# A change to a kernel

A Trainium2 kernel in Tile. Each change is traced through the code before it is run; then its result is given, and at the end why.

## The inputs

From the reference program:

~~~python
D_MODEL = 1024
BATCH = 1
SEQ = 512
DEPTH = 1
CHUNK = 64
Q_BLOCK = 128
N_MEM = 256
EPS = 1e-6
GLA_HEADS = 4
GLA_DK = D_MODEL // 16
GLA_DV = D_MODEL // 8
GLA_LOWRANK = 16
GLA_TAU = 16.0
FOX_HEADS = 8
FOX_DH = D_MODEL // 16
MEM_HEADS = 4
MEM_DH = D_MODEL // 8
D_FF = 4 * D_MODEL
N_BRANCH = 3
GLA_K = GLA_HEADS * GLA_DK
GLA_V = GLA_HEADS * GLA_DV
FOX_W = FOX_HEADS * FOX_DH
MEM_W = MEM_HEADS * MEM_DH
PROJ_SIZES = (GLA_K, GLA_K, GLA_V, GLA_V, GLA_LOWRANK, FOX_W, FOX_W, FOX_W, FOX_HEADS, MEM_W, N_BRANCH * D_MODEL)
D_IN = 2 * GLA_K + 2 * GLA_V + GLA_LOWRANK + 3 * FOX_W + FOX_HEADS + MEM_W + N_BRANCH * D_MODEL
kernel_name = "hybrid_gla_fox_memory_gated_block"
_drawn_inputs = setup_inputs
def setup_inputs(seed: int = 0) -> dict:
    key = jax.random.key(seed)
    ks = jax.random.split(key, 20)
    f32 = jnp.float32
    def nrm(k, shape, fan_in):
        return jax.random.normal(k, shape, f32) * (fan_in ** -0.5)
    def gain(k, shape):
        return 1.0 + 0.02 * jax.random.normal(k, shape, f32)
    L = DEPTH
    return {
        "x": jax.random.normal(ks[0], (BATCH, SEQ, D_MODEL), f32),
        "mem": jax.random.normal(ks[1], (BATCH, N_MEM, D_MODEL), f32),
        "g_mix": gain(ks[2], (L, D_MODEL)),
        "w_in": nrm(ks[3], (L, D_MODEL, D_IN), D_MODEL),
        "w_alpha_up": nrm(ks[4], (L, GLA_LOWRANK, GLA_K), GLA_LOWRANK),
        "b_alpha": 0.02 * jax.random.normal(ks[5], (L, GLA_K), f32),
        "b_forget": jax.random.uniform(ks[6], (L, FOX_HEADS), f32, 1.0, 5.0),
        "g_gla_head": gain(ks[7], (L, GLA_HEADS, GLA_DV)),
        "g_mem": gain(ks[8], (L, D_MODEL)),
        "w_mem_kv": nrm(ks[9], (L, D_MODEL, 2 * MEM_W), D_MODEL),
        "w_gla_o": nrm(ks[10], (L, GLA_V, D_MODEL), GLA_V),
        "w_fox_o": nrm(ks[11], (L, FOX_W, D_MODEL), FOX_W),
        "w_mem_o": nrm(ks[12], (L, MEM_W, D_MODEL), MEM_W),
        "w_out": nrm(ks[13], (L, D_MODEL, D_MODEL), D_MODEL),
        "g_ffn": gain(ks[14], (L, D_MODEL)),
        "w_ff1": nrm(ks[15], (L, D_MODEL, D_FF), D_MODEL),
        "w_ff2": nrm(ks[16], (L, D_FF, D_MODEL), D_FF),
        "g_final": gain(ks[17], (D_MODEL,)),
    }
def setup_inputs(seed=0):
    import zlib
    import numpy as np
    out = dict(_drawn_inputs(seed))
    spreads = {}
    factors = {'g_mix': 3.76,
     'b_alpha': 8.0,
     'g_gla_head': 23.076,
     'g_mem': 8.0,
     'g_ffn': 11.998,
     'g_final': 8.231}
    for name, (base, spread) in spreads.items():
        noise = np.random.default_rng([zlib.crc32(name.encode()), seed]).standard_normal(out[name].shape)
        drawn = base * np.exp(spread * noise) if base else spread * noise
        out[name] = __import__('jax').numpy.asarray(drawn.astype(out[name].dtype))
    for name, factor in factors.items():
        out[name] = (out[name] * factor).astype(out[name].dtype)
    return out
~~~

## The kernel

This version passes the check below. Parts that the changes do not touch are left out, as marked.

~~~python
from contextlib import ExitStack
from functools import partial
from itertools import chain, islice
import concourse.bass as bass
import concourse.tile as tile
from concourse import mybir
from concourse._compat import with_exitstack
F32 = mybir.dt.float32
F32R = mybir.dt.float32r
U8 = mybir.dt.uint8
BF16 = mybir.dt.bfloat16
AF = mybir.ActivationFunctionType
ALU = mybir.AluOpType
AX = mybir.AxisListType
P = 128
D = 1024
S = 512
M = 256
KT = D // P
NT = S // P
NF = 32
EPS = 1e-6
NEG = -1e30
LINE = 128
OFF = {"gq": 0, "gk": 256, "gv": 512, "gg": 1024, "ga": 1536, "fq": 1552, "fk": 2064,
       "fv": 2576, "ff": 3088, "mq": 3096, "gate_gla": 3608, "gate_fox": 4632, "gate_mem": 5656}
def chunk_list():
# ... lines 28 to 37 left out
    L += [("N", "w_in", 2 * j, OFF["gv"]) for j in range(4)]
    for n, c in (("gg", 4), ("mq", 4)):
        L += [("T", "w_in", OFF[n] + P * j) for j in range(c)]
    for g, o in (("gate_fox", "w_fox_o"), ("gate_mem", "w_mem_o"), ("gate_gla", "w_gla_o")):
        for j in range(KT):
            L.append(("T", "w_in", OFF[g] + P * j))
            if j % 2 == 0:
                L.append(("O", o, j // 2))
# ... lines 46 to 52 left out
def hybrid_block(ctx, tc, chunks, wst, xT, memT, xN, cols, gffn, gfin, wup, cst, out):
    nc = tc.nc
    PSUM = bass.MemoryType.PSUM
    index = {c: i for i, c in enumerate(chunks)}
    uid = [0]
    def nm(s):
        uid[0] += 1
        return f"{s}_{uid[0]}"
    cp = ctx.enter_context(tc.tile_pool(name="const", bufs=1))
    wp = ctx.enter_context(tc.tile_pool(name="weights", bufs=3))
    pmm = ctx.enter_context(tc.tile_pool(name="pmm", bufs=4, space=PSUM))
    pa = ctx.enter_context(tc.tile_pool(name="pa", bufs=4, space=PSUM))
    dram = ctx.enter_context(tc.tile_pool(name="dram", bufs=1, space=bass.MemoryType.DRAM))
    def pool(name, side=None, bufs=1):
        return tc.tile_pool(name=name, bufs=bufs, side=side, reuse_waits="tile")
    def mmt(shape=None):
        return pmm.tile(shape or [P, 512], F32, tag="mm", name=nm("mm"))
    def at_(shape=None):
# ... lines 71 to 83 stand in the diff
    tsum = {(n, q): dram.tile([2, P, 1024], F32, name=f"T{n}_{q}") for q in range(1, 4) for n in (1, 2, 3, 4)}
    def sum_ops():
        for q in range(1, 4):
            for n, src, add in ((1, "11", 0), (3, "12", 0), (1, "12", 1), (3, "22", 1), (2, 1, 0), (2, "22", 1), (4, 2, 0),
                                (4, "21", 1)):
                i = index["F", q, 0, src] if isinstance(src, str) else None
                yield tsum[n, q], tsum[src, q] if i is None else wst[i:i + 2], add
    sums = sum_ops()
    chunk_n = [0]
    def next_sum(after):
        chunk_n[0] += 1
        op = next(sums, None) if chunk_n[0] > 8 and chunk_n[0] % 2 else None
        if op is not None:
            to, src, add_ = op
            if add_:
                d = nc.gpsimd.dma_start(to, src, accum_op=ALU.add, max_dma_last_dim=8192)
            else:
                d = nc.gpsimd.dma_start(to, src)
# ... lines 102 to 108 left out
    def split_w(raw):
        hi = wp.tile([P, 1024], F32R, tag="hi", name=nm("whi"))
        lo = wp.tile([P, 1024], F32R, tag="lo", name=nm("wlo"))
        cast = nc.scalar.copy(hi, raw)
        nc.vector.tensor_tensor(lo, raw, f(hi), op=ALU.subtract)
# ... lines 114 to 118 left out
        nc.tensor.matmul(ps, lh, rh, start=start, stop=False)
        nc.tensor.matmul(ps, lh, rl, start=False, stop=False)
        nc.tensor.matmul(ps, ll, rh, start=False, stop=stop)
    def gT(key, rhi, rlo, evac, n=S):
        hi, lo = (t.rearrange("p (k c) -> p k c", k=KT) for t in (get_w(key) if isinstance(key[0], str) else key))
        ps = mmt()
# ... lines 125 to 129 left out
    def gN(keys, lhs, nt, mk, evac, tail=1, get=None):
        pss = [mk() for _ in range(nt)]
        n = len(keys)
        steps = [[j] for j in range(n - tail)] + [list(range(n - tail, n))]
        for js in steps:
            ws = {j: [t.rearrange("p (k c) -> p k c", k=2) for t in (get or get_w)(keys[j])] for j in js}
            for t in range(nt):
                for j in js:
                    for kk in range(2):
                        k = 2 * j + kk
                        a, b = lhs(k, slice(t * P, (t + 1) * P))
                        mm3(pss[t], a, b, ws[j][0][:, kk, :], ws[j][1][:, kk, :], k == 0, k == 2 * n - 1)
                        if k == 2 * n - 1:
                            evac(t, pss[t])
                        yield
    def run(*gens):
# ... lines 146 to 159 stand in the diff
    def split(hi, lo, src):
        nc.scalar.copy(hi, src)
        return nc.vector.tensor_tensor(lo, src, f(hi), op=ALU.subtract).ins
    def sq_cols(pool_, src, n, k, accs, pool_ks, tag):
        e = 1 if k in pool_ks else 0
        eng = nc.gpsimd if e else nc.vector
        if accs[e] is None:
            accs[e] = pool_.tile([P, n], F32, tag=f"{tag}_acc{e}", name=nm("acc"))
            nc.scalar.activation(accs[e], src[:, k, :], AF.Square)
        else:
            sq = pool_.tile([P, n], F32, tag=f"{tag}_sq{e}", name=nm("sq"), bufs=2)
            nc.scalar.activation(sq, src[:, k, :], AF.Square)
            eng.tensor_tensor(accs[e], accs[e], sq, op=ALU.add)
    def rms_cols(pool_, accs, n):
        accs = [a for a in accs if a is not None]
        ps = at_()
        for t in range(n // P):
            for i, a in enumerate(accs):
                nc.tensor.matmul(ps[:, t:t + 1], a[:, t * P:(t + 1) * P], ones[:, 0:1], start=i == 0, stop=i == len(accs) - 1)
        return rsqrt(pool_, ps[:, :n // P], 1.0 / D, n // P)
    def rsqrt(pool_, ss, inv, n):
        ms = pool_.tile([P, n], F32, tag="ms", name=nm("ms"), bufs=2)
        r = pool_.tile([P, n], F32, tag="rr", name=nm("rr"), bufs=2)
        nc.vector.tensor_scalar(ms, ss, inv, EPS, op0=ALU.mult, op1=ALU.add)
        nc.gpsimd.tensor_tensor(r, ms, mhalf[:, :n], op=ALU.pow)
        return r
    def bcast_rows(pool_, r, n, rb):
        ps = at_()
        for t in range(n // P):
            dg = pool_.tile([P, P], F32, tag="dg", name=nm("dg"), bufs=2)
            nc.scalar.mul(dg, ident, r[:, t:t + 1])
            nc.tensor.matmul(ps[:, t * P:(t + 1) * P], ones, dg, start=True, stop=True)
        nc.scalar.copy(rb, ps[:, :n])
# ... lines 193 to 196 left out
    uhi = up.tile([P, KT, S], F32R, tag="uhi", name="uhi")
    ulo = up.tile([P, KT, S], F32R, tag="ulo", name="ulo")
# ... lines 199 to 202 left out
    gkT = [gp.tile([P, S], F32, name=f"gkT{j}") for j in range(2)]
    gqT = [gp.tile([P, S], F32, name=f"gqT{j}") for j in range(2)]
    gv = gp.tile([P, NT, 512], F32, name="gv")
    sg = [gp.tile([P, S], F32, name=f"sg{j}") for j in range(4)]
    ofh = [ofp.tile([P, S], F32R, name=f"ofh{j}") for j in range(4)]
    ofl = [ofp.tile([P, S], F32R, name=f"ofl{j}") for j in range(4)]
# ... lines 209 to 212 left out
    with pool("front") as fp:
        rmb = gv[:, 0, 0:M]
        rxb = fp.tile([P, S], F32, name="rxb")
        memr = fp.tile([P, KT, M], F32, name="memr")
        xr = fp.tile([P, KT, S], F32, name="xr")
        pre = {}
        def lead(key, n, i):
            if key not in pre:
                late = index[key] > 2
                pre[key] = [(fp if late else wp).tile([P, 1024], F32, tag="lead" if late else "raw", name=nm("raw"),
                                                      bufs=2 if late else 3)]
                pre[key] += [wp.tile([P, 1024], F32R, tag=g, name=nm(g)) for g in ("hi", "lo")]
            sl = slice(i * 1024 // n, (i + 1) * 1024 // n)
            raw, hi, lo = (t[:, sl] for t in pre[key])
            nc.sync.dma_start(raw, wst[index[key]][:, sl])
            nc.scalar.copy(hi, raw)
            nc.vector.tensor_tensor(lo, raw, f(hi), op=ALU.subtract)
# ... lines 230 to 235 left out
        ps = at_()
        for _ in range(12):
            nc.tensor.matmul(ps, wz[:, :P], wz, start=True, stop=True)
        nc.scalar.activation(warm, warm, AF.Exp)
        nc.sync.dma_start(cols_s, cols)
        macc, xacc = [None, None], [None, None]
        for j in range(4):
            nc.sync.dma_start(memr[:, 2 * j:2 * j + 2], memT[:, 2 * j:2 * j + 2])
            for k in (2 * j, 2 * j + 1):
                nc.scalar.mul(mxh[:, k, :], memr[:, k, :], gmem[:, k:k + 1])
                nc.vector.scalar_tensor_tensor(mxl[:, k, :], memr[:, k, :], gmem[:, k:k + 1], f(mxh[:, k, :]),
                                               op0=ALU.mult, op1=ALU.subtract)
                if k == 2 * j:
# ... lines 249 to 262 stand in the diff
        get_plain = get_w
        def get_first(key):
            return pre[key][1:] if key in pre else get_plain(key)
        get_w = get_first
        UP = (2, 5)
        def mk_evac(h):
            raw = mk_raw(h)
            nc.vector.tensor_tensor(raw, raw, rmb, op=ALU.mult)
            split(mkh[:, h, :], mkl[:, h, :], raw)
        def mk_raw(h):
            return gkT[h // 2][:, (h % 2) * M:(h % 2) * M + M]
        def mk_proj(h):
            run(gT(("T", "w_mem_kv", P * h), mxh, mxl, lambda ps: nc.scalar.copy(mk_raw(h), ps[:, :M]), n=M))
            for k in (2 * h, 2 * h + 1):
                sq_cols(fp, xr, S, k, xacc, (1, 2, 3), "x")
                if k in UP:
                    nc.scalar.mul(xr[:, k, :], xr[:, k, :], gmix[:, k:k + 1])
        def mv_evac(t, ps):
            nc.scalar.mul(gqT[t], ps, rm[:, t:t + 1])
        mk_proj(0)
        mk_proj(1)
        rm = rms_cols(fp, macc, M)
# ... lines 285 to 291 stand in the diff
        rx = rms_cols(fp, xacc, S)
        for _ in range(5):
            next(mv)
        bcast_rows(fp, rx, S, rxb)
        for k in range(KT):
            ut = fp.tile([P, S], F32, tag="ut", name=nm("ut"), bufs=3)
            if k in UP:
                nc.gpsimd.tensor_tensor(ut, xr[:, k, :], rxb, op=ALU.mult)
            else:
                nc.vector.scalar_tensor_tensor(ut, xr[:, k, :], gmix[:, k:k + 1], rxb, op0=ALU.mult, op1=ALU.mult)
            u_end = split(uhi[:, k, :], ulo[:, k, :], ut)
        run(mv)
        get_w = get_plain
        def mem_split():
            for h in range(4):
                mk_evac(h)
            for t in range(2):
                split(mvh[:, t, :], mvl[:, t, :], gqT[t])
    with pool("fox") as xp:
        gaT = xp.tile([P, S], F32, tag="tt", name="gaT")
        def low_rank():
# ... lines 313 to 315 left out
            nc.scalar.copy(both, raw)
            low = slice(64, P)
            nc.vector.tensor_tensor(w3[:, :, low], raw3[:, :, low], f(w3[:, :, low]), op=ALU.subtract)
# ... lines 319 to 334 left out
        def decay_logs():
            for t in range(NT):
                z = at_()[:, :264]
# ... lines 338 to 343 left out
            nc.vector.tensor_tensor(lf, lf, ab[:, :, 256:], op=ALU.subtract)
            nc.vector.tensor_tensor(la, la, ab[:, :, :256], op=ALU.subtract)
        def decay_sums():
            ps = at_()
# ... lines 348 to 358 left out
        def decay_rows():
            psT = at_()
            nc.tensor.transpose(psT[:32, :P], Fc.rearrange("p t h -> p (t h)"), ident)
            nc.scalar.mul(nF, psT[:32, :P], -1.0)
            for t, (i, j) in enumerate(SLOTS):
                src = nF[8 * t:8 * t + 8, :]
                for b in (i, j):
                    if b is not None:
                        nc.scalar.dma_start(dF[:, b, :], src)
        V = xp.tile([P, NT, 8, 64], F32, name="V")
        PT = [xp.tile([P, 1280], F32, name=f"PT{e}") for e in range(2)]
        Pts = [[xp.tile([P, P * (i + 1)], F32, name=f"P{e}{i}") for i in range(NT)] for e in range(2)]
        QK = {}
        half = [slice(64 * e, 64 * e + 64) for e in range(2)]
        def fox_pair(j):
            Q, K = QK[j] = [[xp.tile([P, S], F32R, tag=f"{a}{b}", name=nm(a), bufs=2) for b in "hl"] for a in "QK"]
            def q_evac(ps):
                nc.scalar.mul(Q[0], ps, 0.125)
                nc.vector.scalar_tensor_tensor(Q[1], ps, 0.125, f(Q[0]), op0=ALU.mult, op1=ALU.subtract)
            yield from proj(OFF["fq"] + P * j, q_evac)
            yield from proj(OFF["fk"] + P * j, lambda ps: split(*K, ps))
        live = {}
        def fox_rows(j):
            live["F", j] = []
            for e in range(2):
                h = 2 * j + e
                F = xp.tile([P, 8, P], F32, tag="nFb", name=nm("nFb"), bufs=4)
                nc.scalar.dma_start(F[:, :7, :], dF[h:h + 1, :7, :].to_broadcast([P, 7, P]))
                diag = F[:, 2:8, :].rearrange("p (a b) c -> p a b c", a=2)[:, :, 0:2, :]
                m = cmask.rearrange("p (a b c) -> p a b c", a=1, b=1).to_broadcast([P, 2, 2, P])
                nc.gpsimd.tensor_tensor(diag, diag, m, op=ALU.add)
                live["F", j].append(F)
            live["s", j] = [[xp.tile([P, NT], F32, tag=f"{n}{e}", name=nm(n), bufs=2) for n in ("mx", "rs", "ri")]
                            for e in range(2)]
        def fox_scores(j, i):
            (qh, ql), (kh, kl) = QK[j]
            n = P * (i + 1)
            w = max(n, 256)
            sl = slice(i * P, (i + 1) * P)
            pss = [at_() for _ in range(2)]
            for a, (q, k) in enumerate(((qh, kh), (qh, kl), (ql, kh))):
                for e in range(2):
                    nc.tensor.matmul(pss[e][:, :w], q[half[e], sl], k[half[e], :w], start=a == 0, stop=a == 2)
            for e in range(2):
                F, Pt, ps = live["F", j][e], Pts[e][i], pss[e]
                mx, rs, ri = live["s", j][e]
                shape = "p (a b c) -> p a b c"
                if i == 3:
                    x, y, z = F.rearrange("p (a b) c -> p a b c", a=2)[:, :, 0:2, :],                         ps.rearrange(shape, a=2, b=2), Pt.rearrange(shape, a=2, b=2)
                elif i == 1:
                    x, y, z = F[:, 0:6, :].rearrange("p (a b) c -> p a b c", a=2)[:, :, 0, :],                         ps[:, :n].rearrange("p (a c) -> p a c", a=2), Pt.rearrange("p (a c) -> p a c", a=2)
                else:
                    x = F[:, 0:3, :] if i else F[:, 6:7, :]
                    x, y, z = x.rearrange("p a c -> p (a c)"), ps[:, :n], Pt
                nc.vector.tensor_tensor_reduce(out=z, in0=y, in1=x, scale=-1.0, scalar=3e38,
                                               op0=ALU.add, op1=ALU.min, accum_out=mx[:, i:i + 1])
                nc.scalar.activation(Pt, Pt, AF.Exp, bias=mx[:, i:i + 1], scale=-1.0, accum_out=rs[:, i:i + 1])
            for e in range(2):
# ... lines 417 to 435 stand in the diff
                for e in range(2):
                    nc.tensor.matmul(po[half[e], kt * P:], V[:, kt, 2 * j + e, :], PT[e][:, c0:c0 + S - kt * P],
                                     start=kt == 0, stop=kt == 3, skip_group_check=True)
            split(ofh[j], ofl[j], po)
        def v_evac(t, ps):
            nc.scalar.copy(V[:, t, :, :].rearrange("p h d -> p (h d)"), ps)
        def gla_q(j):
            return proj(OFF["gq"] + P * j, lambda ps: nc.scalar.mul(gqT[j], ps, 0.125))
        def gla_k(j):
            return proj(OFF["gk"] + P * j, lambda ps: nc.scalar.copy(gkT[j], ps))
        def gla_g(j):
            def evac(ps):
                tt = xp.tile([P, S], F32, tag="tt", name=nm("tt"))
                nc.scalar.activation(tt, ps, AF.Tanh, scale=0.5)
                nc.vector.scalar_tensor_tensor(sg[j], tt, 1.0, ps, op0=ALU.add, op1=ALU.mult)
                nc.vector.tensor_scalar(sg[j], sg[j], ghead[:, j:j + 1], 0.5, op0=ALU.mult, op1=ALU.mult)
# ... lines 452 to 454 left out
        pair = fox_pair(0)
        with tc.issue_after(u_end):
            next(pair)
            mem_split()
        run(pair)
        decay_logs()
        fv = v_chunks(OFF["fv"], v_evac)
        run(islice(fv, 14))
        decay_sums()
        run(islice(fv, 2))
        decay_rows()
# ... lines 466 to 486 stand in the diff
    edge.tile([P, 112], F32, name="edge_pad")
    mp = mst.enter_context(pool("merge", side="right"))
    acc = [mp.tile([P, S], F32, name=f"acc{j}") for j in range(KT)]
    ogp = mst.enter_context(pool("ogla", side="right"))
    ogh = [ogp.tile([P, S], F32R, name=f"ogh{j}") for j in range(4)]
    ogl = [ogp.tile([P, S], F32R, name=f"ogl{j}") for j in range(4)]
    omst = ExitStack()
    omp = omst.enter_context(pool("omem", side="right"))
    omh = [omp.tile([P, S], F32R, name=f"omh{j}") for j in range(4)]
    oml = [omp.tile([P, S], F32R, name=f"oml{j}") for j in range(4)]
    def branch(gate, wo, oh, ol, n, last=None):
        cur = {}
        def gate_evac(ps):
            cur["th"] = th = mp.tile([P, S], F32, tag="th", name=nm("th"))
            nc.scalar.activation(th, ps, AF.Tanh, scale=0.5)
        for j in range(KT):
            yield from gT(("T", "w_in", OFF[gate] + P * j), uhi, ulo, gate_evac)
            th = cur["th"]
            if j % 2 == 0:
                ow = [t.rearrange("p (j k c) -> p j k c", j=2, k=4) for t in get_w(("O", wo, j // 2))]
            py = mmt()
            for k in range(4):
                mm3(py, ow[0][:, j % 2, k, :], ow[1][:, j % 2, k, :], oh[k], ol[k], k == 0, k == 3)
                if k < 3:
                    yield
            if n == 0:
                nc.vector.scalar_tensor_tensor(acc[j], th, 1.0, py, op0=ALU.add, op1=ALU.mult)
            else:
                nc.vector.scalar_tensor_tensor(th, th, 1.0, py, op0=ALU.add, op1=ALU.mult)
                nc.gpsimd.tensor_tensor(acc[j], acc[j], th, op=ALU.add)
            if last is not None:
                h, l = last
                nc.scalar.mul(h[:, j, :], acc[j], 0.5)
                nc.vector.scalar_tensor_tensor(l[:, j, :], acc[j], 0.5, f(h[:, j, :]), op0=ALU.mult, op1=ALU.subtract)
            yield
    with pool("mematt") as ap:
        sc = float(P) ** -0.5
        st = {}
        def mem_q(h):
            def evac(ps):
                st["q", h] = [ap.tile([P, S], F32R, tag=g, name=nm(g), bufs=2) for g in ("qh", "ql")]
                split(*st["q", h], ps)
            return proj(OFF["mq"] + P * h, evac)
        def mem_scores(h):
            qh, ql = st["q", h]
            mx = ap.tile([P, NT], F32, tag="mx", name=nm("mx"), bufs=2)
            rs = ap.tile([P, NT], F32, tag="rs", name=nm("rs"), bufs=2)
            ri = ap.tile([P, NT], F32, tag="ri", name=nm("ri"), bufs=2)
            if h == 0:
                ap.tile([P, LINE - 48], F32, name="stat_pad")
            Pm = st["p", h] = ap.tile([P, NT, M], F32, tag="Pm", name=nm("Pm"), bufs=2)
            for g in range(2):
                ps = at_([P, 2, M])
                for i in range(2):
                    sl = slice((2 * g + i) * P, (2 * g + i + 1) * P)
                    mm3(ps[:, i, :], qh[:, sl], ql[:, sl], mkh[:, h, :], mkl[:, h, :], True, True)
                m2 = mx[:, 2 * g:2 * g + 2]
                nc.vector.tensor_reduce(m2, ps, axis=AX.X, op=ALU.max)
                nc.vector.tensor_scalar(m2, m2, -sc, None, op0=ALU.mult)
# ... lines 546 to 550 left out
            for t in range(NT):
                nc.vector.tensor_scalar(Pm[:, t, :], Pm[:, t, :], ri[:, t:t + 1], None, op0=ALU.mult)
        def mem_turn(h):
            Pm = st["p", h]
            ph, pl = st["t", h] = [ap.tile([P, 2, S], F32R, tag=g, name=nm(g), bufs=1) for g in ("ph", "pl")]
            for m in range(2):
                pt = at_()
                for t in range(NT):
                    nc.tensor.transpose(pt[:, t * P:(t + 1) * P], Pm[:, t, m * P:(m + 1) * P], ident)
                split(ph[:, m, :], pl[:, m, :], pt)
        def mem_values(h):
            ph, pl = st["t", h]
            po = at_()
            for m in range(2):
                sl = slice(h * P, (h + 1) * P)
                mm3(po, mvh[:, m, sl], mvl[:, m, sl], ph[:, m, :], pl[:, m, :], m == 0, m == 1)
            split(omh[h], oml[h], po)
        run(mem_q(0))
        steps = []
        for h in range(6):
# ... lines 571 to 619 stand in the diff
                    for e in range(2):
                        h = 2 * j + e
                        nc.tensor.matmul(pv[o][half[e], t, :], kdT[half[o], t, half[e]], gv[half[o], t, h * P:(h + 1) * P],
                                         start=True, stop=True)
            nc.vector.tensor_copy(prev[:, 1, :], pv[0][:, 0, :])
# ... lines 625 to 664 stand in the diff
            on = gs["o", h]
# ... lines 666 to 681 stand in the diff
    hN = [hp.tile([P, D], F32, name=f"h{t}") for t in range(NT)]
    hss = small(hp, 2 * NT, "hss").rearrange("p (t c) -> p t c", c=2)
    gf = hp.tile([P, D], F32, tag="gf", name="gf")
    nc.sync.dma_start(gf, gffn)
    def sumsq(sq, src, t, c, n):
        nc.scalar.activation(sq, src[:, 512 * c:512 * c + 512], AF.Square, accum_out=hss[:, t, n:n + 1])
        if n == 0:
            nc.vector.tensor_scalar(hss[:, t, 0:1], hss[:, t, 0:1], 1.0 / D, EPS, op0=ALU.mult, op1=ALU.add)
    def rms_tile(pool_, t):
        ms = pool_.tile([P, 1], F32, tag="ms", name=nm("ms"), bufs=2)
        r = pool_.tile([P, 1], F32, tag="rr", name=nm("rr"), bufs=2)
        nc.vector.tensor_scalar(ms, hss[:, t, 1:2], 1.0 / D, hss[:, t, 0:1], op0=ALU.mult, op1=ALU.add)
        nc.gpsimd.tensor_tensor(r, ms, mhalf[:, :1], op=ALU.pow)
        return r
    u2 = [up.tile([P, 4, 4, 256], F32R, tag=g, name=n) for g, n in (("uhi", "u2h"), ("ulo", "u2l"))]
    with pool("outp") as op_:
        mh = op_.tile([P, KT, S], F32R, name="mh")
        ml = op_.tile([P, KT, S], F32R, name="ml")
        for t in range(NT):
            nc.sync.dma_start(hN[t], xN[t * P:(t + 1) * P, :])
        run(branch("gate_gla", "w_gla_o", ogh, ogl, 2, last=(mh, ml)))
# ... lines 703 to 706 left out
        def res_evac(c):
            def go(t, ps):
                cs = slice(512 * c, 512 * c + 512)
                nc.vector.tensor_tensor(hN[t][:, cs], hN[t][:, cs], ps, op=ALU.add)
                sumsq(op_.tile([P, 512], F32, tag="hsq", name=nm("hsq"), bufs=2), hN[t], t, c, c)
                if c == 1:
                    r = rms_tile(op_, t)
                    un[t] = op_.tile([P, D], F32, tag="un", name=nm("un"), bufs=2)
                    for g in range(2):
                        gs_ = slice(512 * g, 512 * g + 512)
                        nc.vector.scalar_tensor_tensor(un[t][:, gs_], hN[t][:, gs_], r, gf[:, gs_], op0=ALU.mult, op1=ALU.mult)
            return go
        un = {}
        def own_w(key):
            hi, lo = (op_.tile([P, 1024], F32R, tag=g, name=nm(g), bufs=4) for g in ("fhi", "flo"))
# ... lines 722 to 725 left out
        run(gN([("N", "w_out", 2 * j, 0) for j in range(4)], of(mh, ml), NT, at_, res_evac(0)))
        c1 = gN([("N", "w_out", 2 * j, 512) for j in range(4)], of(mh, ml), NT, mmt, res_evac(1), tail=4, get=out_w)
        run(islice(c1, 24))
        ws = [[t.rearrange("p (k c) -> p k c", k=KT) for t in own_w(("T", "w_ff1", P * j))] for j in range(2)]
        def u2_turn(t):
            for g in range(2):
                pt = at_([P, 4, P])
                for k in range(4):
                    nc.tensor.transpose(pt[:, k, :], un[t][:, (4 * g + k) * P:(4 * g + k + 1) * P], ident)
                sl = slice(t % 2 * P, t % 2 * P + P)
                last = split(*(x[:, 2 * g + t // 2, :, sl] for x in u2), pt)
                nc.scalar.copy(plain[t // 2, g].rearrange("p (k t) -> p k t", k=4)[:, :, sl], pt)
            return last
        first = [mmt() for _ in ws]
        def half(j, i, ks=range(KT)):
            sl = slice(256 * i, 256 * i + 256)
            for k in ks:
                mm3(first[j][:, sl], ws[j][0][:, k, :], ws[j][1][:, k, :], *(x[:, 2 * (k // 4) + i, k % 4, :] for x in u2),
                    k == 0, k == KT - 1)
        u2_turn(0)
        run(islice(c1, 5))
        u2_turn(1)
        run(c1)
        u2_turn(2)
        half(0, 0)
        half(1, 0, range(4))
        norm_end = u2_turn(3)
        half(1, 0, range(4, KT))
        half(0, 1)
        half(1, 1)
    ORDER = (1, 2, 5, 6, 3, 7, 4)
    with pool("ff") as yp:
# ... lines 758 to 765 left out
            return yp.tile([P, S], F32, tag="sq", name=nm("sq"), bufs=2)
        def sub(to, x, y):
            nc.vector.tensor_tensor(to, x, y, op=ALU.subtract)
        def add(to, x, op=ALU.add):
# ... lines 770 to 790 left out
        def plain_evac(j, ps):
            i, a, to = j // 4, j % 4 // 2, od if j % 2 else ev
            sq = scratch()
# ... lines 794 to 799 left out
        def plain_tile(j):
# ... lines 801 to 808 left out
            to = ps.rearrange("p (h t) -> p h t", h=2)
# ... lines 810 to 813 left out
        def u2_sums():
# ... lines 815 to 818 left out
            for k in range(2):
                sl = slice(512 * k, 512 * k + 512)
# ... lines 821 to 928 left out
        def factor(q, n, i):
            if n in (2, 3):
                return ring(wst[index["B", q, i, {2: "21", 3: "22"}[n]]])
            to, x = {1: (b11, None), 5: (b11, "12"), 6: (b11, "22"), 7: (b12, "22"), 4: (b11, "21")}[n]
            if x is not None:
                send(to[i], wst[index["B", q, i, x]])
            return split_b(to[i])
        def second_product(q):
            for at, n in enumerate(ORDER):
                keep = n in (1, 5)
                if not keep:
                    ps = [mmt() for _ in range(2)]
                else:
                    ps = held.setdefault(n, [at_() for _ in range(2)] if q == 0 else None)
                end = q == NQ - 1 and n == ORDER[-1]
                for js in ([[0, 1]] if end else [[0], [1]]):
                    w = {i: [x.rearrange("p (k c) -> p k c", k=2) for x in factor(q, n, i)] for i in js}
                    for t in range(2):
                        for i in js:
                            for k in range(2):
                                sl = slice(256 * k + t * P, 256 * k + t * P + P)
                                mm3(ps[t], ch[i][:, LEFT[n], sl], cl[i][:, LEFT[n], sl], w[i][0][:, k, :], w[i][1][:, k, :],
                                    i == k == 0 and not (keep and q), i == k == 1 and (not keep or q == NQ - 1))
                        if js[-1] == 1 and not (keep and q < NQ - 1):
# ... lines 953 to 971 left out
        for q in range(1, NQ):
            first_product(q, 0)
            load_blocks(q)
            if q == NQ - 1:
                gl = hp.tile([P, D], F32, tag="gf", name="gl")
                nc.sync.dma_start(gl, gfin)
                for t in range(2):
                    add(C(1, 0, t), R7[t])
                    add(C(1, 1, t), R7[t], ALU.subtract)
            first_product(q, 1)
            second_product(q)
def layout(inputs):
    import numpy as np
    W = {n: np.asarray(inputs[n])[0] for n in ("w_in", "w_mem_kv", "w_gla_o", "w_fox_o", "w_mem_o", "w_out", "w_ff1", "w_ff2")}
    x = np.asarray(inputs["x"])[0]
    mem = np.asarray(inputs["mem"])[0]
    chunks = chunk_list()
    wst = np.zeros((len(chunks), P, 1024), np.float32)
    for i, c in enumerate(chunks):
# ... lines 991 to 994 left out
        elif c[0] == "B":
            _, q, h, (kh, ch) = c
            j = 8 * q + 4 * h + int(kh) - 1
            cs = slice(512 * (int(ch) - 1), 512 * int(ch))
            for n in range(2):
                wst[i, :, 512 * n:512 * n + 512] = W["w_ff2"][(j + 2 * n) * P:(j + 2 * n + 1) * P, cs]
        elif c[0] == "F":
            _, q, h, (kh, ch) = c
            ks = slice(512 * (int(kh) - 1), 512 * int(kh))
# ... lines 1004 to 1007 left out
        elif c[0] == "O":
            wst[i] = W[c[1]][:, 256 * c[2]:256 * c[2] + 256].reshape(4, P, 2, P).transpose(1, 2, 0, 3).reshape(P, -1)
        else:
            g = wst[i].reshape(P, KT, P)
            g[:, :, 0:16] = W["w_in"][:, OFF["ga"]:OFF["ga"] + 16].reshape(KT, P, 16).transpose(1, 0, 2)
            g[:, :, 32:40] = W["w_in"][:, OFF["ff"]:OFF["ff"] + 8].reshape(KT, P, 8).transpose(1, 0, 2)
# ... lines 1014 to 1020 stand in the diff
    cols[48, 20] = 1.0
    wup = np.zeros((P, 264), np.float32)
    for o in (0, 64):
        wup[o:o + 16, 0:256] = np.asarray(inputs["w_alpha_up"])[0]
        wup[o + 32:o + 40, 256:264] = np.eye(8, dtype=np.float32)
    wup[48, 0:256] = np.asarray(inputs["b_alpha"])[0]
    wup[48, 256:264] = np.asarray(inputs["b_forget"])[0]
# ... lines 1028 to 1042 stand in the diff
        "gfin": np.ascontiguousarray(np.broadcast_to(np.asarray(inputs["g_final"]), (P, D))),
        "wup": wup, "cst": cst,
    }
    return chunks, arrays
def build(chunks, arrays):
    import concourse.bacc as bacc
    nc = bacc.Bacc("TRN2", target_bir_lowering=False, num_devices=1)
    args = [nc.dram_tensor(f"in_{n}_dram", a.shape, mybir.dt.from_np(a.dtype), kind="ExternalInput").ap()
            for n, a in arrays.items()]
    out = nc.dram_tensor("out_0_dram", (S, D), F32, kind="ExternalOutput").ap()
# ... lines 1053 to 1056 left out
def kernel(**inputs):
# ... lines 1058 to 1061 left out
    return r.results[0]["out_0_dram"].reshape(1, S, D)
~~~

## The check

Each version is built for the chip and then run in the instruction-level simulator with its race detector on. The run must end, and the outputs must be finite and agree with the reference within bounds. A version can fail by a data race, a semaphore race, a deadlock, NaN or inf, wrong values, a read of memory that it has not written, or a refusal by the build. The simulator fills memory that was never written with NaN and refuses most reads of bytes that still belong to an earlier tile. Tile gives a tile its slot at its first write; tiles of one tag take their slots in the order in which the code first writes them, while other ready work may be reordered; a deadlock over slots is found when the kernel is built.

## Change 1, to the kernel above

~~~diff
--- before.py
+++ after.py
@@ -71,13 +71,13 @@
         return pa.tile(shape or [P, 512], F32, tag="a", name=nm("a"))
     def f(ap):
         return ap.bitcast(F32)
-    cst_s = cp.tile([P, 7 * P + 8], F32, name="cst_s")
-    cols_s = cp.tile([P, 24], F32, name="cols_s")
-    msk_s = cp.tile([P, 2, P], U8, name="msk_s")
+    cst_s = cp.tile([P, 6 * P], F32, name="cst_s")
+    cols_s = cp.tile([P, 32], F32, name="cols_s")
+    msk_s = cp.tile([P, 256], U8, name="msk_s")[:, :64]
     wup_s = cp.tile([P, 264], F32, name="wup_s")
     ident, ones, tri, tri64 = (cst_s[:, i * P:(i + 1) * P] for i in range(4))
-    cmask = cst_s[:, 6 * P:7 * P]
-    mhalf = cst_s[:, 7 * P:7 * P + 8]
+    cmask = cst_s[:, 4 * P:5 * P]
+    mhalf = cst_s[:, 5 * P + 64:6 * P]
     gmix, gmem, ghead, ones_row = cols_s[:, 0:8], cols_s[:, 8:16], cols_s[:, 16:20], cols_s[:, 20:21]
     def small(pool_, n, tag, name=None, bufs=1):
         return pool_.tile([P, LINE], F32, tag=tag, name=name or nm(tag), bufs=bufs)[:, :n]
@@ -146,14 +146,12 @@
         for g in gens:
             for _ in g:
                 pass
-    def weave(steps, units, *gens):
+    def weave(steps, *gens):
         fill = chain(*gens)
-        done = 0
-        for i, st in enumerate(steps):
-            st()
-            due = units * (i + 1) // len(steps)
-            while done < due and next(fill, fill) is not fill:
-                done += 1
+        for units, *fns in steps:
+            for st in fns:
+                st()
+            run(islice(fill, units))
         run(fill)
     def of(hi, lo):
         return lambda k, sl: (hi[:, k, sl], lo[:, k, sl])
@@ -249,14 +247,14 @@
                     lead(chunks[0], 4, j)
         lead(chunks[1], 1, 0)
         nc.sync.dma_start(cst_s[:, :2 * P], cst[:, :2 * P])
-        nc.sync.dma_start(cst_s[:, 7 * P:], cst[:, 7 * P:])
+        nc.sync.dma_start(cst_s[:, 5 * P:], cst[:, 5 * P:])
         lead(chunks[2], 1, 0)
         for j in range(4):
             nc.sync.dma_start(xr[:, 2 * j:2 * j + 2], xT[:, 2 * j:2 * j + 2])
             if j == 1:
                 lead(chunks[3], 1, 0)
         lead(chunks[4], 1, 0)
-        nc.sync.dma_start(cst_s[:, 2 * P:7 * P], cst[:, 2 * P:7 * P])
+        nc.sync.dma_start(cst_s[:, 2 * P:5 * P], cst[:, 2 * P:5 * P])
         nc.sync.dma_start(wup_s, wup)
         for k in range(KT):
             sq_cols(fp, memr, M, k, macc, range(KT), "m")
@@ -285,7 +283,7 @@
         mk_proj(2)
         bcast_rows(fp, rm, M, rmb)
         mk_proj(3)
-        nc.vector.tensor_copy(msk_s.rearrange("p a b -> p (a b)"), cst_s[:, 4 * P:6 * P])
+        nc.vector.tensor_copy(msk_s, cst_s[:, 5 * P:5 * P + 64])
         mv = gN([("N", "w_mem_kv", 2 * j, 512) for j in range(4)], of(mxh, mxl), 2, mmt, mv_evac)
         for _ in range(2):
             next(mv)
@@ -417,19 +415,22 @@
                 mx, rs, ri = live["s", j][e]
                 nc.vector.reciprocal(ri[:, i:i + 1], rs[:, i:i + 1])
                 nc.vector.tensor_scalar(Pts[e][i], Pts[e][i], ri[:, i:i + 1], None, op0=ALU.mult)
-        def fox_turn(e):
-            Ps, pt = Pts[e], PT[e]
-            b0, b1, b2 = at_(), at_(), at_()
-            for i in range(NT):
-                nc.tensor.transpose(b0[:, i * P:(i + 1) * P], Ps[i][:, 0:P], ident)
-            nc.scalar.copy(pt[:, 0:512], b0)
-            for i in range(1, NT):
-                nc.tensor.transpose(b1[:, (i - 1) * P:i * P], Ps[i][:, P:2 * P], ident)
-            nc.tensor.transpose(b1[:, 3 * P:], Ps[3][:, 3 * P:], ident)
-            nc.vector.tensor_copy(pt[:, 512:1024], b1)
-            for i in range(2, NT):
-                nc.tensor.transpose(b2[:, (i - 2) * P:(i - 1) * P], Ps[i][:, 2 * P:3 * P], ident)
-            nc.scalar.copy(pt[:, 1024:1280], b2[:, :256])
+        def fox_turn():
+            for e in range(2):
+                Ps, pt = Pts[e], PT[e]
+                b0, b1 = at_(), at_()
+                for i in range(NT):
+                    nc.tensor.transpose(b0[:, i * P:(i + 1) * P], Ps[i][:, 0:P], ident)
+                nc.scalar.copy(pt[:, 0:512], b0)
+                for i in range(1, NT):
+                    nc.tensor.transpose(b1[:, (i - 1) * P:i * P], Ps[i][:, P:2 * P], ident)
+                nc.tensor.transpose(b1[:, 3 * P:], Ps[3][:, 3 * P:], ident)
+                nc.vector.tensor_copy(pt[:, 512:1024], b1)
+            b2 = at_()
+            for e in range(2):
+                for i in range(2, NT):
+                    nc.tensor.transpose(b2[:, (2 * e + i - 2) * P:(2 * e + i - 1) * P], Pts[e][i][:, 2 * P:3 * P], ident)
+                nc.scalar.copy(PT[e][:, 1024:1280], b2[:, 256 * e:256 * e + 256])
         def fox_values(j):
             po = at_()
             for kt, c0 in enumerate((0, 512, 1024, 896)):
@@ -466,21 +467,20 @@
         run(fv)
         run(fox_pair(1))
         gvg = v_chunks(OFF["gv"], lambda t, ps: nc.scalar.copy(gv[:, t, :], ps))
-        def step(fn, *a):
-            if fn is fox_scores:
-                for i in a[1:]:
-                    fn(a[0], i)
-                if a[1] == 2 and a[0] < 3:
-                    fox_rows(a[0] + 1)
-            else:
-                fn(*a)
+        def scores(j, i):
+            fox_scores(j, i)
+            fox_scores(j, i + 1)
+            if i and j < 3:
+                fox_rows(j + 1)
+        fox_rows(0)
         steps = []
-        for j in range(5):
-            for fn, *a in ((fox_turn, 0), (fox_turn, 1), (fox_scores, j, 0, 1), (fox_scores, j, 2, 3), (fox_values, j - 1)):
-                if (j < 4) if fn is fox_scores else (j > 0):
-                    steps.append(partial(step, fn, *a))
-        fox_rows(0)
-        weave(steps, 128, gla_k(0), gla_k(1), gla_q(0), gla_q(1), fox_pair(2), fox_pair(3), gvg,
+        for j in range(4):
+            if j:
+                steps.append((9, fox_turn))
+            steps.append((9, partial(scores, j, 0)))
+            steps.append((14, partial(scores, j, 2)) + ((partial(fox_values, j - 1),) if j else ()))
+        steps += [(9, fox_turn), (0, partial(fox_values, 3))]
+        weave(steps, gla_k(0), gla_k(1), gla_q(0), gla_q(1), fox_pair(2), fox_pair(3), gvg,
               *[gla_g(j) for j in range(4)])
     mst = ExitStack()
     edge = mst.enter_context(pool("edge", side="right"))
@@ -571,49 +571,40 @@
             for fn, i in ((mem_values, h - 2), (mem_turn, h - 1), (lambda i: run(mem_q(i)), h + 1), (mem_scores, h)):
                 if 0 <= i < 4:
                     steps.append(partial(fn, i))
-        weave(steps, 96, branch("gate_fox", "w_fox_o", ofh, ofl, 0))
+        weave([(6, st) for st in steps], branch("gate_fox", "w_fox_o", ofh, ofl, 0))
     kvst.close()
     ofst.close()
     with pool("gla") as lp:
         NC = 8
-        qpos, qneg = (lp.tile([P, S], F32, name=n) for n in ("qpos", "qneg"))
-        kdT = lp.tile([P, NT, P], F32, name="kdT")
         half = [slice(64 * e, 64 * e + 64) for e in range(2)]
         gs = {}
         def decays(j):
             pb = at_()
             for t in range(NT):
                 nc.tensor.matmul(pb[:, t * P:(t + 1) * P], la[:, t, j * P:(j + 1) * P], tri64, start=True, stop=True)
-            ep = lp.tile([P, S], F32, tag="ep", name=nm("ep"))
-            en = lp.tile([P, S], F32, tag="en", name=nm("en"))
-            bl = small(lp, NC, "bl").rearrange("p (c o) -> p c o", o=1)
-            dec = small(lp, NC, "dec")
-            ek = lp.tile([P, NC, 64], F32, tag="ek", name=nm("ek"))
-            pb3 = pb.rearrange("p (c t) -> p c t", c=NC)
+            ep, en, ek, kn, kp = (lp.tile([P, S], F32, name=f"{n}{j}") for n in ("ep", "en", "ek", "kn", "kp"))
+            bl = small(lp, NC, f"bl{j}").rearrange("p (c o) -> p c o", o=1)
+            dec = small(lp, NC, f"dec{j}")
+            ek3, pb3 = (x.rearrange("p (c t) -> p c t", c=NC) for x in (ek, pb))
             nc.vector.tensor_copy(bl, pb3[:, :, 63:64])
-            nc.vector.tensor_tensor(ek, pb3, bl.to_broadcast([P, NC, 64]), op=ALU.subtract)
+            nc.vector.tensor_tensor(ek3, pb3, bl.to_broadcast([P, NC, 64]), op=ALU.subtract)
             nc.scalar.activation(ep, pb, AF.Exp)
             nc.scalar.activation(en, pb, AF.Exp, scale=-1.0)
             nc.scalar.activation(ek, ek, AF.Exp, scale=-1.0)
             nc.scalar.activation(dec, bl.rearrange("p c o -> p (c o)"), AF.Exp)
-            kn = lp.tile([P, S], F32, tag="kn", name=nm("kn"))
-            kp = lp.tile([P, S], F32, tag="kp", name=nm("kp"))
-            kd = lp.tile([P, S], F32, tag="kd", name=nm("kd"))
-            nc.vector.tensor_tensor(kd, gkT[j], ek.rearrange("p c t -> p (c t)"), op=ALU.mult)
-            nc.vector.tensor_tensor(kn, gkT[j], en, op=ALU.mult)
-            nc.vector.tensor_tensor(kp, gkT[j], ep, op=ALU.mult)
-            nc.vector.tensor_tensor(qpos, gqT[j], ep, op=ALU.mult)
-            nc.vector.tensor_tensor(qneg, gqT[j], en, op=ALU.mult)
-            gs["d", j] = dec, kn, kp, kd
+            for to, x, y in ((ek, gkT, ek), (kn, gkT, en), (kp, gkT, ep), (ep, gqT, ep), (en, gqT, en)):
+                nc.vector.tensor_tensor(to, x[j], y, op=ALU.mult)
+            gs["d", j] = dec, ek, ((kn, ep), (kp, en))
         def key_turn(j):
-            kd = gs["d", j][3]
+            kd = gs["d", j][1]
             pk = at_([P, NT, P])
             for t in range(NT):
                 nc.tensor.transpose(pk[:, t, :], kd[:, t * P:(t + 1) * P], ident)
-            nc.scalar.copy(kdT, pk)
+            gs["k", j] = lp.tile([P, NT, P], F32, name=f"kdT{j}")
+            nc.scalar.copy(gs["k", j], pk)
         def states(j):
-            dec = gs["d", j][0]
-            prev = gs["s", j] = lp.tile([P, NC, P], F32, tag="prev", name=nm("prev"))
+            dec, kdT = gs["d", j][0], gs["k", j]
+            prev = gs["s", j] = lp.tile([P, NC, P], F32, name=f"prev{j}")
             pv = [at_([P, 4, P]) for _ in range(2)]
             for t in range(NT):
                 for o in range(2):
@@ -625,40 +616,42 @@
             for c in range(1, NC - 1):
                 nc.vector.scalar_tensor_tensor(prev[:, c + 1, :], prev[:, c, :], dec[:, c:c + 1], pv[c % 2][:, c // 2, :],
                                                op0=ALU.mult, op1=ALU.add)
-        def gla_scores(j, m):
-            _, kn, kp, _ = gs["d", j]
-            kk, qq = ((kn, qpos), (kp, qneg))[m]
-            if m == 0:
-                gs["a", j] = [lp.tile([P, NT, P], F32, tag="at", name=nm("at"), bufs=2) for _ in range(2)]
-                for at in gs["a", j]:
-                    nc.gpsimd.memset(at, 0.0)
-            ps = [at_([P, NT, P]) for _ in range(2)]
+        def gla_scores(j):
+            at = gs["a", j] = lp.tile([P, 2, NT, 64], F32, name=f"at{j}")
+            ps = [at_([P, 2, NT, 64]) for _ in range(2)]
+            for m, (kk, qq) in enumerate(gs["d", j][2]):
+                for t in range(NT):
+                    for o in range(2):
+                        sl = slice(t * P + 64 * o, t * P + 64 * o + 64)
+                        for e in range(2):
+                            nc.tensor.matmul(ps[e][half[o], m, t, :], kk[half[e], sl], qq[half[e], sl], start=True, stop=True)
+            for e in range(2):
+                nc.scalar.copy(at[:, e], ps[e][:, 0])
+                nc.vector.copy_predicated(at[:, e], msk_s.rearrange("p (a c) -> p a c", a=1).to_broadcast([P, NT, 64]),
+                                          ps[e][:, 1])
+        def gla_intra(j):
+            at = gs["a", j]
+            pos = gs["p", j] = [at_([P, NT, P]) for _ in range(2)]
             for t in range(NT):
-                sl = slice(t * P, (t + 1) * P)
                 for e in range(2):
-                    nc.tensor.matmul(ps[e][:, t, :], kk[half[e], sl], qq[half[e], sl], start=True, stop=True)
-            for e in range(2):
-                nc.vector.copy_predicated(gs["a", j][e], msk_s[:, m:m + 1, :].to_broadcast([P, NT, P]), ps[e])
+                    h = 2 * j + e
+                    for o in range(2):
+                        nc.tensor.matmul(pos[e][half[o], t, :], at[half[o], e, t, :], gv[half[o], t, h * P:(h + 1) * P],
+                                         start=t == 0, stop=t == 0, skip_group_check=True)
         def gla_values(j):
-            ats, prev = gs["a", j], gs["s", j]
-            pos = [at_([P, NT, P]) for _ in range(2)]
-            for e in range(2):
-                h = 2 * j + e
-                for t in range(NT):
-                    nc.tensor.matmul(pos[e][:, t, :], ats[e][:, t, :], gv[:, t, h * P:(h + 1) * P], start=t == 0, stop=t == 0,
-                                     skip_group_check=True)
+            prev, qpos, pos = gs["s", j], gs["d", j][2][0][1], gs["p", j]
             for c in range(1, NC):
                 for e in range(2):
                     nc.tensor.matmul(pos[e][half[c % 2], c // 2, :], qpos[half[e], 64 * c:64 * c + 64], prev[half[e], c, :],
                                      start=False, stop=True, skip_group_check=True)
             for e in range(2):
                 h, po = 2 * j + e, pos[e]
-                sq = lp.tile([P, NT, P], F32, tag="sq", name=nm("sq"))
+                sq = lp.tile([P, NT, P], F32, tag="sq", name=nm("sq"), bufs=2)
                 ss = lp.tile([P, NT], F32, tag="ss", name=nm("ss"), bufs=2)
                 nc.scalar.activation(sq, po, AF.Square)
                 nc.vector.tensor_reduce(ss, sq, axis=AX.X, op=ALU.add)
                 r = rsqrt(lp, ss, 1.0 / P, NT)
-                on = gs["o", h] = lp.tile([P, NT, P], F32, tag="on", name=nm("on"), bufs=2)
+                on = gs["o", h] = lp.tile([P, NT, P], F32, name=f"on{h}")
                 for t in range(NT):
                     nc.vector.tensor_scalar(on[:, t, :], po[:, t, :], r[:, t:t + 1], None, op0=ALU.mult)
         def gla_turn(h):
@@ -666,16 +659,14 @@
             pt = at_()
             for t in range(NT):
                 nc.tensor.transpose(pt[:, t * P:(t + 1) * P], on[:, t, :], ident)
-            og = lp.tile([P, S], F32, tag="og", name=nm("og"))
+            og = lp.tile([P, S], F32, tag="og", name=nm("og"), bufs=2)
             nc.vector.tensor_tensor(og, pt, sg[h], op=ALU.mult)
             split(ogh[h], ogl[h], og)
-        def idle(_):
-            pass
-        steps = [partial(fn, *i) for fn, *i in (
-            (decays, 0), (idle, 0), (idle, 0), (key_turn, 0), (gla_scores, 0, 0), (states, 0), (gla_scores, 0, 1), (idle, 0),
-            (gla_values, 0), (decays, 1), (gla_turn, 0), (gla_turn, 1), (key_turn, 1), (gla_scores, 1, 0), (states, 1),
-            (gla_scores, 1, 1), (idle, 0), (gla_values, 1), (gla_turn, 2), (gla_turn, 3))]
-        weave(steps, 96, branch("gate_mem", "w_mem_o", omh, oml, 1))
+        def call(units, fn, *js):
+            return (units, *(partial(fn, j) for j in js))
+        steps = [call(20, decays, 0, 1), call(0, key_turn, 0), call(8, gla_scores, 0), call(0, key_turn, 1), call(8, gla_scores, 1),
+                 call(12, states, 0, 1), call(4, gla_intra, 0, 1), call(22, gla_values, 0, 1), call(0, gla_turn, *range(4))]
+        weave(steps, branch("gate_mem", "w_mem_o", omh, oml, 1))
     gst.close()
     omst.close()
     hp = ctx.enter_context(pool("h"))
@@ -1014,7 +1005,7 @@
             g[:, :, 64:] = g[:, :, :64]
     def tl(a):
         return np.ascontiguousarray(a.T.reshape(KT, P, -1).transpose(1, 0, 2))
-    cols = np.zeros((P, 24), np.float32)
+    cols = np.zeros((P, 32), np.float32)
     cols[:, 0:8] = np.asarray(inputs["g_mix"])[0].reshape(KT, P).T
     cols[:, 8:16] = np.asarray(inputs["g_mem"])[0].reshape(KT, P).T
     cols[:, 16:20] = np.asarray(inputs["g_gla_head"])[0].T
@@ -1028,15 +1019,14 @@
     s = np.arange(P)[:, None]
     t = np.arange(P)[None, :]
     same = (s // 64) == (t // 64)
-    cst = np.zeros((P, 7 * P + 8), np.float32)
+    cst = np.zeros((P, 6 * P), np.float32)
     cst[:, 0:P] = np.eye(P)
     cst[:, P:2 * P] = 1.0
     cst[:, 2 * P:3 * P] = s <= t
     cst[:, 3 * P:4 * P] = np.where(same & (s <= t), 1.0 / 16.0, 0.0)
-    cst[:, 4 * P:5 * P] = same & (s <= t)
-    cst[:, 5 * P:6 * P] = same & (s > t)
-    cst[:, 6 * P:7 * P] = np.where(t > s, NEG, 0.0)
-    cst[:, 7 * P:7 * P + 8] = -0.5
+    cst[:, 4 * P:5 * P] = np.where(t > s, NEG, 0.0)
+    cst[:, 5 * P:5 * P + 64] = s % 64 > t[:, :64]
+    cst[:, 5 * P + 64:] = -0.5
     arrays = {
         "wst": wst, "xT": tl(x), "memT": tl(mem), "xN": np.ascontiguousarray(x), "cols": cols,
         "gffn": np.ascontiguousarray(np.broadcast_to(np.asarray(inputs["g_ffn"])[0], (P, D))),
~~~

### Trace

1. Hunks in order.
- Constants: `cst_s` is 768 columns, `cols_s` 32, `msk_s` a 64-column U8 view; `cmask` and `mhalf` move.
- `weave` takes explicit unit counts per step.
- The `cst` DMA ranges move; `msk_s` is copied from columns 640:704.
- `fox_turn` handles both e; one `b2` PSUM tile (tag "a") is shared.
- Fox step list with new unit counts.
- The mem weave uses 6 units per step.
- GLA: per-j tiles, in-place products, 64×64 score matmuls, new `gla_intra`, new step order, PSUM tag "a" (4 slots).
- Host `cols` and `cst` layout.

2. Constants. The DMAs cover 0:256, 640:768 and 256:640, which is all 768 columns. `cmask` 512:640 matches the host NEG block. `mhalf` 704:768 is -0.5, and n is at most 4. `msk_s` is written once before GLA and only its 64 columns are read. The mask `s % 64 > t` selects key after query, the old m=1 mask. The mem weave had 96 units over 16 steps, so 6 each; unchanged.

3. Does the fox weave read a projection before it is traced? The unit counts of `proj` and `v_chunks` are in lines left out. The old total of 128 resolves as eight per T chunk: 4×8 + 2×16 + 32 + 4×8 = 128. Then `fox_pair(2)` ends at unit 48 and `fox_pair(3)` at 64. Cumulative units: j=0: 9, 23; j=1: 32, 41, 55; j=2: 64, then `scores(2, 0)`. `scores(3, 0)` runs at 96. Both pairs are traced by then. `fox_pair(2)` starts at unit 32, after `scores(0, 2)` released the Q/K slots of j=0. `fox_pair(3)` starts at 48, after `scores(1, 2)` at 41. `fox_turn` precedes the `scores(j, 0)` that overwrites `Pts`, and `fox_values(j-1)` precedes the next turn that overwrites `PT`. The order holds.

4. Shared `b2`. e=0 writes columns 0:256, ScalarE copies them, and then e=1 transposes into 256:512 of the same bank. The Trainium skill, "PSUM — Partial Sum Buffer", says two engines on one bank × quadrant collide even at disjoint columns. Tile serializes same-bank pairs of two engines within a tensor, so the e=1 transposes follow the copy. Five "a" tiles are used on four slots; each is read straight after its writes, so `b2` gets a free slot once an earlier copy ends.

5. GLA slots on tag "a".
- `decays` 0 and 1: two `pb` tiles, freed by their own readers.
- `key_turn`: 1 tile. `gla_scores`: 2 tiles. Each is evacuated in its own step.
- `states(0)`, `states(1)`: 4 `pv` tiles, freed by the `prev` chain on VectorE, which needs only `dec` and `pv`.
- `gla_intra` 0 and 1: 4 `pos` tiles, held until `gla_values`, which allocates no "a" tile (`rsqrt` uses SBUF).
- The filler `branch` uses `mmt` only. `gla_turn` takes slots after the `on` writes.
No cycle forms.

6. In-place products in `decays`. The order is kd into `ek`, `kn` from `en`, `kp` from `ep`, then `ep` becomes qpos and `en` becomes qneg. The readers of the plain exponentials come first. The pairs `((kn, ep), (kp, en))` equal the old `(kn, qpos), (kp, qneg)`, and `gs["d", j][2][0][1]` is qpos. Values are preserved.

7. `gla_scores`. `ps[e][half[o], m, t, :]` is [64, 64], with operands on `half[e]`. The row tile is e and the bank is `ps[e]`, so each row tile has its own bank. The o index only selects a column tile. Every matmul has start=True and stop=True; later starts clear bits, not data. All 2×4×64 columns on both halves are written. `at[:, e]` is filled by the copy of m=0 and then overwritten where the key is after the query. The 3-D operand forms follow the old call. Chunk-local blocks match the old `same` masks.

8. `gla_intra` written-bits. The loop order is t, e, o, with `start=t == 0`. For `pos[e]`, t=0, o=0 clears the bank's bits on quadrants 0-1 and writes columns 0:128. o=1 clears quadrants 2-3 only. For t=1..3 the columns 128t:128t+128 find clear bits, so they overwrite and set them. In `gla_values`, c=1 adds onto `half[1]`, column block 0; c=4 onto `half[0]`, block 2; c=7 onto `half[1]`, block 3. All of those bits are set. The sums are right.

9. `gla_intra` row tiles. The line is `nc.tensor.matmul(pos[e][half[o], t, :], at[half[o], e, t, :], gv[half[o], t, ...])`. Operands start at partition 0 for o=0 and 64 for o=1. The row tile therefore follows o, while the bank follows e. Issue order at t=0:
- (e0,o0): row 0, bank pos0
- (e0,o1): row 64, bank pos0
- (e1,o0): row 0, bank pos1
- (e1,o1): row 64, bank pos1

Adjacent matmuls from different row tiles write one PSUM tile. The Trainium skill, "TensorE: Matmul & The Clock Gate", states that row-tiled matmuls run concurrently, about 4 ns apart. Tile gives two TensorE instructions queue order only, which does not suffice across row tiles of one tiling mode on one bank × quadrant, and no other engine's access lies between these two.

10. Do disjoint quadrants close it? o=0 writes partitions 0-63 and o=1 writes 64-127. The PSUM page measured the collision for row tiles on one bank × quadrant. It also quotes AWS: column tiles may share a bank, but different row tiles cannot access the same bank at the same time, and software must synchronize them. That statement carries no quadrant exception. The passing code keeps to it: `states` uses `pv[o]` with row o, scores use `ps[e]` with row e, and `gla_values` uses `pos[e]` with row e. The shared banks in `states` and `fox_values` differ only in column tile. `gla_intra` is the first place where two row tiles write one bank.

11. `gla_values` adds a further case. It writes `pos[0][half[1], 0, :]` from row tile 0 onto bytes that `gla_intra` wrote from row tile 64, in the same bank × quadrant. Four filler units of `branch` matmuls are traced between them, and those are not a semaphore. The old code wrote those bytes with full 128-row matmuls.

12. Space. Per-j tiles: 10×2 KiB for decays, 4 KiB `kdT`, 8 KiB `prev`, 4 KiB `at`, 8 KiB `on`, 8 KiB `sq`/`og`, about 54 KiB against about 34 KiB before. The other pools are partly left out, so the total cannot be formed; the fox and `kvst`/`ofst` pools are closed by then.

13. Weighing. Constants, slots, written-bits and values close. The open fault is the pair (e0,o0), (e0,o1) in `gla_intra(0)`: two row tiles write bank `pos[0]` back to back with queue order only, on every schedule. The doubt is that their quadrants are disjoint, which a detector working per bank × quadrant would accept; the step 11 case then remains. A space refusal is possible but cannot be shown. The forecast is a PSUM bank conflict, reported as a data race.

Verdict before the run: it fails with a data race (chance of passing: 42 in 100).

### Result

The version failed with a data race.

~~~text
PsumBankConflict: PSUM bank conflict (core 0): PE WRITE(a_457_3120) and the earlier PE WRITE(a_457_3120) both use PSUM bank 4, partitions 64-95, and nothing orders them: the earlier instruction is PE instruction #1749 and engine PE is only synchronized with PE instructions through #1699. PSUM collision: two Tensor Engine matmuls from different row tiles (stationary operands at SBUF partitions 64 and 0, tiling mode 64x64) write the same PSUM bank quadrant (partitions 64-127 and 64-127) without ordering. The PE array runs different row tiles of one tiling mode concurrently; on trn2 this is NRT error 1004 (PSUM_COLLISION) at 4 or more fp32 columns per matmul and silently wrong sums at 1-2 columns.
Prior Instruction I-3135 :  PE Matmult out=[dt.float32@a_457_3120_set+33152:[[512, 64], [1, 128]]] in=[dt.float32@gv_106_set+132608:[[2048, 64], [1, 128]], dt.float32@at0_2864_set+32960:[[512, 64], [1, 64]]] start_tensor_calc=False stop_tensor_calc=False tile_size=(64, 64) tile_position=(64, 64) 
Current Instruction I-3175 :  PE Matmult out=[dt.float32@a_457_3120_set+32768:[[512, 64], [1, 128]]] in=[dt.float32@prev0_3019_set+128:[[1024, 64], [1, 128]], dt.float32@ep0_2728_set+64:[[512, 64], [1, 64]]] start_tensor_calc=False stop_tensor_calc=True tile_size=(64, 64) tile_position=(0, 64) 
~~~

## Trying a fix

Step 11 found it: I-3135 is `gla_intra` (`gv`, `at0`, row tile 64), I-3175 is `gla_values` c=1 (`prev0`, `ep0`, row tile 0), both on `a_457_3120`, bank 4, partitions 64-127. `pos[1][half[0]]` mirrors it. The two products need separate tiles, summed off PSUM.

~~~diff
--- before.py
+++ after.py
@@ -632,5 +632,5 @@
         def gla_intra(j):
             at = gs["a", j]
-            pos = gs["p", j] = [at_([P, NT, P]) for _ in range(2)]
+            pos = [at_([P, NT, P]) for _ in range(2)]
             for t in range(NT):
                 for e in range(2):
@@ -639,20 +639,26 @@
                         nc.tensor.matmul(pos[e][half[o], t, :], at[half[o], e, t, :], gv[half[o], t, h * P:(h + 1) * P],
                                          start=t == 0, stop=t == 0, skip_group_check=True)
+            for e in range(2):
+                h = 2 * j + e
+                on = gs["o", h] = lp.tile([P, NT, P], F32, name=f"on{h}")
+                nc.scalar.copy(on, pos[e])
         def gla_values(j):
-            prev, qpos, pos = gs["s", j], gs["d", j][2][0][1], gs["p", j]
+            prev, qpos = gs["s", j], gs["d", j][2][0][1]
+            pos = [at_([P, NT, P]) for _ in range(2)]
             for c in range(1, NC):
                 for e in range(2):
                     nc.tensor.matmul(pos[e][half[c % 2], c // 2, :], qpos[half[e], 64 * c:64 * c + 64], prev[half[e], c, :],
-                                     start=False, stop=True, skip_group_check=True)
+                                     start=True, stop=True)
             for e in range(2):
-                h, po = 2 * j + e, pos[e]
+                on, po = gs["o", 2 * j + e], pos[e]
+                nc.vector.tensor_tensor(on[:, 1:, :], on[:, 1:, :], po[:, 1:, :], op=ALU.add)
+                nc.vector.tensor_tensor(on[half[1], 0, :], on[half[1], 0, :], po[half[1], 0, :], op=ALU.add)
                 sq = lp.tile([P, NT, P], F32, tag="sq", name=nm("sq"), bufs=2)
                 ss = lp.tile([P, NT], F32, tag="ss", name=nm("ss"), bufs=2)
-                nc.scalar.activation(sq, po, AF.Square)
+                nc.scalar.activation(sq, on, AF.Square)
                 nc.vector.tensor_reduce(ss, sq, axis=AX.X, op=ALU.add)
                 r = rsqrt(lp, ss, 1.0 / P, NT)
-                on = gs["o", h] = lp.tile([P, NT, P], F32, name=f"on{h}")
                 for t in range(NT):
-                    nc.vector.tensor_scalar(on[:, t, :], po[:, t, :], r[:, t:t + 1], None, op0=ALU.mult)
+                    nc.vector.tensor_scalar(on[:, t, :], on[:, t, :], r[:, t:t + 1], None, op0=ALU.mult)
         def gla_turn(h):
             on = gs["o", h]
~~~

Each bank × quadrant now sees one row tile per tile lifetime, and slot reuse waits for the evacuating engine. The existing `on` tiles hold the partial sums, so SBUF does not grow, and at most four "a" tiles are live. The adds skip the never-written `half[0]`, t=0 block. Disjoint quadrants inside `gla_intra` remain shared by row tiles; the run passed them. A later hidden fault or a changed placement is the main risk. Chance of passing: 85 in 100.

The patched version passed the check.

The run confirms the forecast; the patched version was not run on a chip. It cures the reported fault. The try's "need separate tiles" is too strong: a real wait between the two products on one tile would order them too. The patch gives up summing both products in PSUM, adding four ScalarE copies and eight VectorE adds. Inside `gla_intra`, row tiles still share a bank on disjoint quadrants, the other place to separate.

## Why change 1 failed

The message states the rule: two row tiles of one tiling mode may not write one bank × quadrant unordered, even at different columns. The Trainium skill, "PSUM — Partial Sum Buffer", measures the same, but also quotes AWS forbidding the whole bank, which is wider.

Before the change the intra-chunk matmuls used all 128 rows, so row tile e was the only 64-row tile writing `pos[e]`.

On a chip an overlap raises error 1004. Whether these two overlap, with 18 `gla_intra` matmuls and the filler traced between them, is not run. The adjacent o=0, o=1 pair stays in the passing version, and its safety on a chip is not run either.

The trace in hindsight. The trace ranked the wrong pair first. Step 13 is false in "The open fault is the pair (e0,o0), (e0,o1)": those write partitions 0-63 and 64-127, the check accepts them, and the patched version keeps them. Step 11 held the real cause, but step 13 used it only as a fallback. The reported earlier write is the one at t=3, columns 384:512, so shared bytes were not needed.

The result settles step 13's doubts: the detector works per bank × quadrant, and the build found space. Step 3 inferred the unit counts of `proj` and `v_chunks` from the old 128, since those lines are left out. Step 12 could not form a total. Step 2 is false in "96 units over 16 steps, so 6 each; unchanged": the loop over `range(6)` makes 4 + 4 + 3 + 4 = 15 steps, so the old code gave 6 or 7 units to each, while the new code gives 6 to each and leaves the rest to the final `run(fill)`. The reported fault does not rest on that.

To carry over. When matmuls that write one PSUM tile use less than the full 128 rows, list the operand start partition and the output quadrants of every matmul that writes that PSUM tile, later accumulating ones included. Where two row tiles of one tiling mode meet on one bank × quadrant, look for a real wait or an explicit drain between them, whatever their columns.
